# A change to a kernel

A Trainium2 kernel in raw Bass. Each change is traced through the code before it is run; then its result is given, and at the end why.

## The inputs

From the reference program:

~~~python
D_MODEL = 1024
BATCH = 1
SEQ = 256
DEPTH = 1
DEC_BATCH = 8
DEC_SEQ = 1
PAST_LEN = 2048
PAGE_SIZE = 128
N_META = 16
N_HEADS = 8
Q_RANK = 256
KV_RANK = 256
NOPE_DIM = 64
ROPE_DIM = 32
QK_DIM = NOPE_DIM + ROPE_DIM
V_DIM = D_MODEL // N_HEADS
ROPE_BASE = 10000.0
ATTN_SCALE = 1.0 / math.sqrt(QK_DIM)
POOL_WIDTH = D_MODEL // 2
POOL_WINDOWS = (2, 4, 8, 16)
N_POOL_GROUPS = len(POOL_WINDOWS)
POOL_GROUP = POOL_WIDTH // N_POOL_GROUPS
POOL_OUT_GROUP = D_MODEL // N_POOL_GROUPS
POOL_HIST = max(POOL_WINDOWS) - 1
N_EXPERTS = 32
TOP_K = 4
D_FF = D_MODEL
SWIGLU_LIMIT = 7.0
SWIGLU_ALPHA = 1.702
MOE_BLOCK = 128
Q_BLOCK = 128
EPS = 1e-6
IN_COLS = Q_RANK + KV_RANK + ROPE_DIM + POOL_WIDTH + 2 * D_MODEL
kernel_name = 'mla_pool_moe_hybrid_step'
~~~

The reference program's inputs, by name, type and shape:

~~~text
x_prompt: float32 [1, 256, 1024]
x_sample: float32 [8, 1, 1024]
cache_ckv: float32 [1, 160, 128, 256]
cache_krope: float32 [1, 160, 128, 32]
state_pool: float32 [1, 8, 15, 512]
page_table: int32 [8, 16]
meta_tokens: float32 [16, 1024]
norm1_g: float32 [1, 1024]
w_in: float32 [1, 1024, 3104]
q_norm_g: float32 [1, 256]
w_uq: float32 [1, 256, 768]
kv_norm_g: float32 [1, 256]
w_uk: float32 [1, 8, 64, 256]
w_uv: float32 [1, 8, 256, 128]
w_pool: float32 [1, 4, 128, 256]
pool_scale: float32 [1, 1024]
w_out: float32 [1, 1024, 1024]
norm2_g: float32 [1, 1024]
w_router: float32 [1, 1024, 32]
b_router: float32 [1, 32]
w_gate_up: float32 [1, 32, 1024, 2048]
b_gate_up: float32 [1, 32, 2048]
w_down: float32 [1, 32, 1024, 1024]
b_down: float32 [1, 32, 1024]
final_norm_g: float32 [1024]
~~~

## The kernel

This version passes the check below. Parts that the changes do not touch are left out, as marked.

~~~python
from contextlib import ExitStack
import concourse.bass as bass
from concourse import mybir
F32 = mybir.dt.float32
I32 = mybir.dt.int32
U32 = mybir.dt.uint32
ALU = mybir.AluOpType
ACT = mybir.ActivationFunctionType
AX = mybir.AxisListType
P = 128
D = 1024
KD = D // P
SEQ, META, NB = 256, 16, 8
LP = META + SEQ
T = LP + NB
ROWS_IN = (P, P, T - 2 * P)
NT = len(ROWS_IN)
LAST = LP - 2 * P
K0 = META + P
TM = SEQ + NB
ROWS = (P, P, NB)
QT = SEQ // P
H = 8
C = 256
CT = C // P
R = 32
NO = 64
QK = NO + R
PW = 512
G = 4
HIST = 15
PAGES, PAGE, PAST = 16, 128, 2048
NE = 32
SL = 64
CAP = SL - NB
NP = NE // 2
PASSES = -(-SEQ // CAP)
SCALE = (NO + R) ** -0.5
EPS = 1e-6
LIMIT, ALPHA = 7.0, 1.702
QKV = 2 * C + R
SLOT = 4096
NSLOT = 10
NLOW = 6
EXTRA = (4, 5, 6, 7, 8, 9)
NBUF = 3
NEG = -1.0e30
ARENA = 55200
SCRATCH = 8192
CONST = {}
_at = 0
FRONT = (("rope", T), ("rope0", T), ("fold", P), ("fold_hi", P), ("mask1", LP), ("invcnt", G * 16),
# ... lines 53 to 56 left out
NCONST = _at
VECS = 2 * KD + 2 * CT
def build(nc, a, o):
    with ExitStack() as ctx:
        def sem(name):
            return ctx.enter_context(nc.semaphore(name))
        arena = ctx.enter_context(nc.sbuf_tensor("arena", [P, ARENA], F32))
        ps = ctx.enter_context(nc.psum_tensor("ps", [P, 8, 512], F32))
        top = [0]
        def at(start, n):
            return arena[:, start:start + n]
        def take(n):
            start = top[0]
            top[0] += n
            assert top[0] <= ARENA, top[0]
            return start
# ... lines 73 to 97 left out
        TQ = TM + 24
# ... lines 99 to 106 left out
        vals = xn
        h2 = xn
        late0 = start + 2 * D
        start = take(CT * H * NO)
# ... lines 111 to 127 left out
        small = at(take(64), 64)
# ... lines 129 to 165 left out
        def part(n, rows=P):
            scratch[0] += n
            return at(scratch[0] - n, n)[0:rows, :]
# ... lines 169 to 190 left out
        b_gu = at(take(512), 512)
        pick = at(take(QT * P), QT * P).rearrange("p (t u s) -> p t u s", t=QT, u=2)
        pickg = at(take(QT * P), QT * P).rearrange("p (t u s) -> p t u s", t=QT, u=2)
        pick_bias = at(take(P), P)
        rank = at(take(QT * NE), QT * NE).rearrange("p (t e) -> p t e", t=QT)
        assert top[0] <= end
        y_rows = SL + NB
        y_sample = x[0:y_rows, 2, :]
        b_down = x[P - NE:P, 2, :]
        gatesT = y_short[P - NE:P, 0:NT * P].rearrange("p (t n) -> p t n", t=NT)
        pickT = at(hT0 + 4 * D, QT * P).rearrange("p (t n) -> p t n", t=QT)
        assert 4 * D + QT * P <= KD * (T + TQ)
        gate, sgm, up = (at(hT0 + D * j, D) for j in range(3))
        hidT = at(hT0 + 3 * D, D).rearrange("p (j n) -> p j n", j=KD)
        hid, ye = gate, up
# ... lines 206 to 245 left out
        s_merged, x_late, in_xm = sem("s_merged"), sem("x_late"), sem("in_xm")
        pe_wo, x_mid = sem("pe_wo"), sem("x_mid")
        h2_ready, pe_h2T, h2T_act, h2T_dve = (sem(n) for n in ("h2_ready", "pe_h2T", "h2T_act", "h2T_dve"))
        pe_logit, top_ready, e_top, sel_ready, pe_rank, rank_ready, most_ready = (
# ... lines 250 to 256 left out
        pe_pick, pickT_ready, pe_hidT, hidT_act, hidT_dve, pe_down, ye_ready = (
            sem(n) for n in ("pe_pick", "pickT_ready", "pe_hidT", "hidT_act", "hidT_dve", "pe_down", "ye_ready"))
        short_out, gate_kept, comb_half, x_half = (
            sem(n) for n in ("short_out", "gate_kept", "comb_half", "x_half"))
        pe_comb, y_added, y_final = sem("pe_comb"), sem("y_added"), sem("y_final")
        block = ctx.enter_context(nc.Block())
# ... lines 263 to 268 left out
        def _(sp):
# ... lines 270 to 283 left out
            sp.wait_ge(sumsq, 3)
            for t in range(QT):
                sp.dma_start(x[:, t, :], a["x_prompt"][0, P * t:P * t + P, :]).then_inc(in_xm, 16)
            sp.wait_ge(x_late, 1)
# ... lines 288 to 298 left out
            for j in range(4):
                if j == 0:
# ... lines 301 to 303 left out
                    sp.wait_ge(p_sample, G + 1)
                else:
                    sp.wait_ge(pv_done, NB)
                dst = low[j].rearrange("p (k u n) -> p k u n", k=KD, u=2)
# ... lines 308 to 318 left out
            def load(p, c, dst, signal):
                rows, k = (gu_rows, c // 2) if c < 8 else (dn_rows, c // 2 - 4)
                sp.dma_start(dst.unsqueeze(1), rows[:, bass.ds(2 * p + c % 2, 1), k, :]).then_inc(signal, 16)
            def refill(p, r, rounds):
                for c in range(12):
                    i = 12 * r + c
                    if i >= NSLOT:
                        sp.wait_ge(chunk_free, rounds * 60 + i - NSLOT + 2 - i % 2)
                        load(p, c, slot[i % NSLOT], in_chunk[i % NSLOT])
            for c in range(4):
                sp.wait_ge(gab_done, c + 1)
                load(0, c, slot[c], in_chunk[c])
            sp.wait_ge(pe_wo, 2)
            sp.wait_ge(out_small, 176)
            for b in range(4):
# ... lines 334 to 353 left out
            with sp.If(count > CAP):
                sp.wait_ge(chunk_free, 12 * NP)
                with sp.Fori(0, PASSES - 1) as j:
                    with sp.Fori(0, NP) as p:
                        for c in range(12):
                            s = EXTRA[c % 6]
                            sp.wait_ge(chunk_free, (j * NP + p) * 12 + 12 * NP + c - 6 + 2 - c % 2)
                            load(p, c, slot[s], in_chunk[s])
            for t in range(QT):
                sp.wait_ge(y_final, 1 + t)
                sp.dma_start(o["y_p"][0, P * t:P * t + P, :], h2[:, t, :]).then_inc(out_y, 16)
            sp.wait_ge(y_final, 3)
            sp.dma_start(o["y_s"][:, 0, :], x[0:NB, 2, :]).then_inc(out_y, 16)
# ... lines 367 to 370 left out
            def link(ins):
                made[0] += 1
                ins.then_inc(pool_step, 1)
                pool.wait_ge(pool_step, made[0])
            pool.memset(ones, 1.0).then_inc(ones_ready, 1)
            pool.wait_ge(idx_ready, 1)
            def start_cache(b):
                u = b % NBUF
                off = bass.IndirectOffsetOnAxis(ap=idx[:, b:b + 1], axis=0)
                pool.indirect_dma_start(cache_c[u], None, cache_c_rows, off).then_inc(in_cache[u], 16)
                pool.indirect_dma_start(cache_r[u], None, cache_r_rows, off).then_inc(in_cache[u], 16)
# ... lines 382 to 427 left out
        def _(pe):
# ... lines 429 to 433 left out
            for k in range(KD):
                if k >= 4:
                    pe.wait_ge(hT_act if k % 2 == 0 else hT_dve, (k - 4) // 2 + 1)
                for t in range(NT):
                    n = ROWS_IN[t]
# ... lines 439 to 441 left out
            for k in range(KD):
                pe.wait_ge(hT_act if k % 2 == 0 else hT_dve, k // 2 + 1)
                if k % 4 == 0:
                    pe.wait_ge(in_qkv[k // 4], 16)
# ... lines 446 to 455 left out
            for k in range(CT):
                bank = 3 if k == 0 else 4
                if k == 1:
                    pe.wait_ge(zsq_ready, 1)
# ... lines 460 to 519 left out
            for t in range(NT):
                lo, rows = (META + P * t, P) if t < QT else (0, META)
                if t == 2:
                    pe.wait_ge(q_rows_ready, 1)
# ... lines 524 to 547 left out
            def turn_latents(b, u, s):
                for i in range(4):
                    key = cache_c[u][:, (4 * s + i) * C:(4 * s + i + 1) * C]
                    for k in range(CT):
                        m = nc.tensor.transpose(ps[:, 3 * (s % 2) + k, P * i:P * i + P], key[:, P * k:P * k + P], ident)
                m.then_inc(pe_kt, 1)
            def turn_rope(u):
                for s in range(4):
                    m = nc.tensor.transpose(ps[:, 2, P * s:P * s + P], cache_r[u][:, P * s:P * s + P], ident)
                m.then_inc(pe_kt, 1)
            def score(b, u, first):
# ... lines 559 to 561 left out
                for k in range(CT):
                    for s in range(4):
                        if s == 3:
                            pe.wait_ge(kt_act if k == 0 else kt_dve, (4 * b + 4) if k == 0 else (5 * b + 5))
                        mm(ps[32 * s:32 * s + 32, 6, :], qLb[:, u, k, :], keysT[:, k, 512 * s:512 * s + 512],
                           start=(k == 0), stop=False, skip_group_check=True)
# ... lines 568 to 573 left out
            def turn_probs(b, first):
                pe.wait_ge(e_ready, b + 1)
                if not first:
                    pe.wait_ge(pt_ready, b)
                for i in range(4):
                    m = nc.tensor.transpose(ps[:, 7, P * i:P * i + P], probs_s[:, P * i:P * i + P], ident)
                m.then_inc(pe_pt, 1)
            def weigh(b, u, first):
                pe.wait_ge(pt_ready, b + 1)
                if not first:
                    pe.wait_ge(o_ready, b)
                for i in range(4):
                    for s in range(4):
                        m = mm(ps[32 * s:32 * s + 32, 5, 0:C], probsT_s[:, P * i + 32 * s:P * i + 32 * s + 32],
                               cache_c[u][:, (4 * s + i) * C:(4 * s + i + 1) * C], start=(i == 0), stop=(i == 3))
                m.then_inc(pv_done, 1)
# ... lines 590 to 615 left out
            def merge_stage(h):
                if h:
                    pe.wait_ge(y_merged, h)
                if h == 0:
                    pe.wait_ge(merge_in, 1)
                    for k in range(3):
                        n = P if k < 2 else R
                        mm(ps[0:NB, 6, 0:64], ones[0:n, 0:NB], qk_new[0:n, 64 * k:64 * k + 64],
                           start=(k == 0), stop=(k == 2))
# ... lines 625 to 656 left out
            def keys(h):
                if h >= 2:
                    pe.wait_ge(k_ready, h)
                for k in range(CT):
                    m = mm(ps[0:NO, 0, 0:LP], w_ukT[:, k, NO * h:NO * h + NO], cT[:, k, 0:LP],
                           start=(k == 0), stop=(k == CT - 1))
                m.then_inc(pe_k, 1)
            def score_head(h):
                pe.wait_ge(k_ready, h + 1)
                if h:
                    pe.wait_ge(s_masked, h)
                k = kT[:, h % 2, :]
                mm(ps[:, 1, 0:K0], qT[:, h, 0:P], k[:, 0:K0], start=True, stop=True)
                mm(ps[:, 1, K0:K0 + LP], qT[:, h, P:2 * P], k[:, 0:LP], start=True, stop=True).then_inc(pe_s, 1)
            w_out = [low[4 + n].rearrange("p (k n) -> p k n", k=KD) for n in range(2)]
            def project(t, n, bank):
                pe.wait_ge(in_wo[n], 16)
                for k in range(KD):
                    if k == KD - 1:
                        pe.wait_ge(y_merged, H)
                        pe.wait_ge(a_merged, H)
                    m = mm(ps[:, bank, :], mT[:, k, P * t:P * t + P], w_out[n][:, k, :],
                           start=(k == 0), stop=(k == KD - 1))
                m.then_inc(pe_wo, 1)
            pe.wait_ge(kT_rope, 2)
            keys(0)
            score_head(0)
            for h in range(H):
# ... lines 685 to 712 left out
                E = probs[:, h % 2, :]
# ... lines 714 to 722 left out
                ET = probsT[:, h % 2, :]
# ... lines 724 to 736 left out
            for k in range(KD):
                for n in range(2):
                    r = 64 * (k % 2) + 32 * n
                    m = mm(ps[r:r + 32, 2, :], mT[:, k, SEQ:TQ], w_out[n][:, k, :], start=(k < 2), stop=(k >= KD - 2))
            m.then_inc(pe_wo, 1)
            project(0, 1, 1)
            def keep_warm(n, bank=6):
                for _ in range(n):
                    mm(ps[:, bank, :], ident, ident.unsqueeze(1).to_broadcast([P, 4, P]), start=True, stop=True)
            def turn_h2(t, j, banks):
                n = ROWS[t]
                pe.wait_ge(h2_ready, 1 + j)
                for k in range(KD):
                    m = nc.tensor.transpose(ps[:, banks[k // 4], P * (k % 4):P * (k % 4) + n],
                                            h2[0:n, t, P * k:P * k + P], ident[0:n, 0:n])
                    if k % 4 == 3:
                        m.then_inc(pe_h2T, 1)
            def logits(t, j):
                pe.wait_ge(h2T_act, j + 1)
                pe.wait_ge(h2T_dve, j + 1)
                for k in range(KD):
                    m = mm(ps[0:ROWS[t], 7, NE * t:NE * t + NE], hT[:, k, P * t:P * t + ROWS[t]], w_rt[:, k, :],
                           start=(k == 0), stop=(k == KD - 1))
                m.then_inc(pe_logit, 1)
            pe.wait_ge(short_out, 1)
            mm(ps[0:NB, 3, :], const["fold64"][:, 32:32 + NB], y_short, start=True, stop=True)
            mm(ps[0:NB, 2, :], const["fold64"][:, 0:NB], y_short, start=True, stop=True).then_inc(pe_wo, 1)
            project(1, 0, 4)
            turn_h2(0, 0, (0, 1))
# ... lines 766 to 780 left out
            pe.wait_ge(sel_ready, 1)
            for t in range(QT):
                for s in range(t + 1):
                    mm(ps[:, 5, NE * t:NE * t + NE], const["before"] if s == t else ones, sel[:, s, :],
                       start=(s == 0), stop=(s == t))
            for s in range(QT):
                m = mm(ps[0:1, 5, NE * QT:NE * QT + NE], ones[:, 0:1], sel[:, s, :], start=(s == 0), stop=(s == QT - 1))
            m.then_inc(pe_rank, 1)
            keep_warm(1)
            pe.sem_inc(pe_comb, 1)
            def gather(count):
                pe.wait_ge(pick_ready, count)
                for k in range(KD):
                    for t in range(QT):
                        m = mm(ps[:, 6 + k // 4, P * (k % 4):P * (k % 4) + P], h2[:, t, P * k:P * k + P],
                               pick[:, t, :, :].rearrange("p u s -> p (u s)"), start=(t == 0), stop=(t == QT - 1))
                m.then_inc(pe_gather, 1)
            def uses(s):
                return 12 * NP // NSLOT + (s < 12 * NP % NSLOT)
            def ring(r, rounds):
                def chunk(c):
                    i = 12 * r + c
                    s = i % NSLOT
                    pe.wait_ge(in_chunk[s], rounds * 96 + 16 * (i // NSLOT + 1))
                    return slot[s]
                return chunk
            def extra_ring(m):
                def chunk(c):
                    s = EXTRA[c % 6]
                    pe.wait_ge(in_chunk[s], m * 32 + 16 * (uses(s) + c // 6 + 1))
                    return slot[s]
                return chunk
            def pair(n, chunk, extra, ahead, first=False, last=False):
                if extra:
                    gather(n + 1)
                pe.wait_ge(xg_ready, n + 1)
                pe.wait_ge(pickg_ready, n + 1)
                for t in range(QT):
                    m = nc.tensor.transpose(ps[:, 7, P * t:P * t + P], pickg[:, t, :, :].rearrange("p u s -> p (u s)"),
                                            ident)
# ... lines 821 to 826 left out
                for c in range(4):
                    w = [chunk(2 * c + e).rearrange("p (k b n) -> p k b n", k=2, b=4) for e in range(2)]
                    order = ([(kk, b) for b in (0, 2, 1, 3) for kk in range(2)] if c == 3 else
                             [(kk, b) for kk in range(2) for b in range(4)])
                    for j, (kk, b) in enumerate(order):
# ... lines 832 to 839 left out
                    if c == 0:
                        pe.wait_ge(in_bias, 80)
                        for b in range(4):
                            q = slice(32 * b, 32 * b + NE)
                            mm(ps[:, b, :], pick_bias[q, :], b_gu[q, :], start=False, stop=False,
                               skip_group_check=True)
                        if last:
                            pe.wait_ge(sample_added, NP)
                            pe.wait_ge(pickT_ready, n + 1)
                            pe.wait_ge(y_added, 2 * n + 2)
                            for u in range(2):
                                half = slice(512 * u, 512 * u + 512)
                                mm(ps[0:NB, 6 + u, :], const["fold64"][0:y_rows, 0:NB], y_sample[:, half],
                                   start=True, stop=False, skip_group_check=True)
                                mm(ps[0:NB, 6 + u, :], gatesT[:, 2, 0:NB], b_down[:, half], start=False, stop=False,
                                   skip_group_check=True)
                    if last and c in (1, 2):
                        keep_warm(2, 5)
                if ahead:
                    pe.wait_ge(pickT_ready, n + 1)
                    gather(n + 2)
                pe.wait_ge(gate_ready, 2 * n + 2)
                pe.wait_ge(y_added, 2 * n + 2)
                for u in range(2):
                    pe.wait_ge(hid_ready, 2 * n + u + 1)
                    for j in range(4):
                        m = nc.tensor.transpose(ps[:, 4 + u, P * j:P * j + P],
                                                hid[:, 512 * u + P * j:512 * u + P * j + P], ident)
                    m.then_inc(pe_hidT, 1)
                for c in range(2):
                    pe.wait_ge(hidT_act if c == 0 else hidT_dve, n + 1)
                    if first and c == 1:
                        pe.wait_ge(in_bias, 80)
                        pe.wait_ge(gate_kept, 3)
                        pe.wait_ge(hid_ready, 2 * n + 2)
                        for t in range(2):
                            for u in range(2):
                                mm(ps[:, 2 + 2 * t + u, :], gatesT[:, t, :], b_down[:, 512 * u:512 * u + 512],
                                   start=True, stop=False, skip_group_check=True)
                    w = [chunk(8 + 2 * c + e).rearrange("p (k u n) -> p k u n", k=4, u=2) for e in range(2)]
                    order = ([(kk, u) for u in range(2) for kk in range(4)] if c == 1 else
                             [(kk, u) for kk in range(4) for u in range(2)])
                    for j, (kk, u) in enumerate(order):
                        for e in range(2):
                            m = mm(ps[SL * e:SL * e + SL, u, :], hidT[:, 4 * c + kk, SL * e:SL * e + SL],
                                   w[e][:, kk, u, :], start=(c == 0 and kk == 0), stop=(c == 1 and kk == 3),
                                   skip_group_check=True)
                            if j == 7:
                                m.then_inc(chunk_free, 1)
                        if c == 1 and j == 3:
                            m.then_inc(pe_down, 1)
                pe.wait_ge(pickT_ready, n + 1)
                pe.wait_ge(ye_ready, 2 * n + 1)
                pe.wait_ge(hid_ready, 2 * n + 2)
                for t in range(2):
                    m = mm(ps[:, 2 + 2 * t, :], pickT[:, t, :], ye[:, 0:512], start=not first, stop=True,
                           skip_group_check=first)
                    if last:
                        m.then_inc(comb_half, 1)
                pe.wait_ge(ye_ready, 2 * n + 2)
                for t in range(2):
                    m = mm(ps[:, 3 + 2 * t, :], pickT[:, t, :], ye[:, 512:D], start=not first, stop=True,
                           skip_group_check=first)
                    m.then_inc(pe_comb, 1)
                if last:
                    for u in range(2):
                        m = mm(ps[0:NB, 6 + u, :], own_gate[0:y_rows, :], ye[0:y_rows, 512 * u:512 * u + 512],
                               start=False, stop=True, skip_group_check=True)
                    m.then_inc(pe_wo, 1)
            gather(1)
            pair(0, ring(0, 0), False, True, first=True)
            with pe.Fori(0, 2) as g:
                for r in range(1, 6):
                    pair(g * 5 + r, ring(r, g), False, True)
            for r in range(1, 6):
                pair(10 + r, ring(r, 2), False, r < 5, last=r == 5)
            pe.wait_ge(most_ready, 1)
            count = pe.value_load(most_i[0:1, 0:1], min_val=0, max_val=T)
            with pe.If(count > CAP):
                with pe.Fori(0, PASSES - 1) as j:
                    with pe.Fori(0, NP) as p:
                        pair(j * NP + p + NP, extra_ring(j * NP + p), True, False)
        @block.scalar
        def _(act):
            def copy(out, in_):
                return act.activation(out, in_, ACT.Copy)
            for r0, name, n in ((0, "norm1_g", KD), (KD, "pool_scale", KD), (2 * KD, "q_norm_g", CT),
                                (2 * KD + CT, "kv_norm_g", CT)):
                act.dma_start(vrow[r0:r0 + n, :], a[name].rearrange("l (k p) -> (l k) p", p=P)).then_inc(in_vec, 16)
            act.dma_start(pt, a["page_table"].rearrange("(a b) s -> a (b s)", a=1).to_broadcast([P, NB * PAGES])
                          ).then_inc(in_pt_g2, 16)
            act.wait_ge(in_x, 80)
            act.wait_ge(x_zero, 1)
            for t in (0, 2):
                n = ROWS_IN[t]
                act.activation(x[0:n, t, :], x_in[0:n, t, :], ACT.Square, accum_out=small[0:n, t:t + 1]
                               ).then_inc(sumsq, 1)
            act.wait_ge(meansq, 1)
            act.activation(small[:, 8:8 + NT], small[:, 4:4 + NT], ACT.Sqrt).then_inc(root, 1)
            act.wait_ge(pe_vec, 1)
            copy(vecT, ps[:, 7, 0:VECS]).then_inc(vec_ready, 1)
            act.wait_ge(vec_ready, 1)
            for k in range(0, KD, 2):
                act.wait_ge(pe_hT, k + 1)
                act.activation(hT[:, k, :], ps[:, k % 4, 0:T], ACT.Copy, scale=vecT[:, k:k + 1]).then_inc(hT_act, 1)
            for j in range(4):
                act.wait_ge(z_copied, j + 1)
                act.activation(zsq[:, j, :], zT[:, j, :], ACT.Square).then_inc(zsq_ready, 1)
            for k in range(CT):
                act.wait_ge(pe_ukT, k + 1)
                copy(w_ukT[:, k, :], ps[:, 3 + k, :]).then_inc(ukT_ready, 1)
            for j in range(2):
                act.wait_ge(meansq, 2 + j)
                act.activation(r_bc[:, j, :], r_bc[:, j, :], ACT.Sqrt).then_inc(root, 1)
            act.wait_ge(pe_hist, 1)
            copy(s_ext[:, :, :, 0:HIST], ps[:, 5, :].rearrange("p (g n) -> p g n", g=G)[:, :, 0:NB * HIST]
                 .rearrange("p g (b t) -> p g b t", b=NB)).then_inc(hist_ready, 1)
            act.wait_ge(pe_kr, 1)
            copy(krT, ps[:, 0, 0:T]).then_inc(kr_ready, 1)
            act.wait_ge(kr_ready, 1)
            for u in range(2):
                copy(kT[NO:P, u, :], krT[NO:P, 0:LP]).then_inc(kT_rope, 1)
            for g in range(G):
                act.wait_ge(pe_p, g + 1)
                copy(p_ext[:, g, 16:16 + LP], ps[:, 6 + g % 2, 0:LP]).then_inc(p_prompt, 1)
            act.wait_ge(pe_ql, 1)
            copy(q_rows, ps[:, 7, :]).then_inc(q_rows_ready, 1)
            for j in range(6):
                act.wait_ge(pe_v, j + 1)
                rows = P if j < 4 else META
                copy(vals[0:rows, j // 2, 512 * (j % 2):512 * (j % 2) + 512], ps[0:rows, 1 + j % 4, :]
                     ).then_inc(v_ready, 1)
            def exponents(b):
                act.wait_ge(s_max, 2 * b + 2)
                act.activation(probs_s, ps[:, 6, :], ACT.Exp, bias=small[:, 12:13], scale=SCALE,
                               accum_out=small[:, 14:15]).then_inc(e_ready, 1)
            def take_probs(b):
                act.wait_ge(pe_pt, b + 1)
                copy(probsT_s, ps[:, 7, :]).then_inc(pt_ready, 1)
            def take_out(b, one):
                act.wait_ge(pv_done, b + 1)
                copy(o_part[:, one, :].rearrange("p b c -> p (b c)"), ps[:, 5, 0:C]).then_inc(o_ready, 1)
            def batch(b, count):
                if count != 0:
                    act.wait_ge(s_done, b)
                    exponents(b - 1)
                for s in range(4):
                    act.wait_ge(pe_kt, 5 * b + (1, 2, 4, 5)[s])
                    copy(keysT[:, 0, 512 * s:512 * s + 512], ps[:, 3 * (s % 2), :]).then_inc(kt_act, 1)
                    if count != 0:
                        if s == 1:
                            take_probs(b - 1)
                        if s == 2:
                            take_out(b - 1, slice(0, 1) if count == 1 else bass.ds(b - 1, 1))
            batch(0, 0)
            batch(1, 1)
# ... lines 996 to 1001 left out
            for h in range(H):
# ... lines 1003 to 1006 left out
                for j, (lo, hi) in enumerate(((0, K0), (K0, K0 + LP))):
                    e = probs[:, h % 2, lo:hi]
                    act.activation(e, e, ACT.Exp, bias=small[:, 20 + j:21 + j], scale=SCALE,
                                   accum_out=small[:, 24 + j:25 + j]).then_inc(p_exp, 1)
                if h == 0:
                    act.wait_ge(merge_in, 2)
# ... lines 1013 to 1031 left out
            act.dma_start(norm2_g, a["norm2_g"].to_broadcast([P, D])).then_inc(in_pt_g2, 16)
            def take_h2T(t, j, bank):
                act.wait_ge(pe_h2T, 2 * j + 1)
                copy(hT[:, 0:4, P * t:P * t + ROWS[t]],
                     ps[:, bank, :].rearrange("p (k n) -> p k n", k=4)[:, :, 0:ROWS[t]]).then_inc(h2T_act, 1)
            act.wait_ge(pe_wo, 2)
            copy(y_short, ps[:, 2, :]).then_inc(short_out, 1)
            for j, (t, bank) in enumerate(((0, 0), (2, 2), (1, 4))):
                n = ROWS[t]
                if j == 2:
                    for i, (tt, bb) in enumerate(((0, 0), (2, 2))):
                        take_h2T(tt, i, bb)
                act.wait_ge(x_mid, (4, 4, 6)[j])
                act.activation(h2[0:n, t, :], x[0:n, t, :], ACT.Square, accum_out=small[0:n, t:t + 1]
                               ).then_inc(sumsq, 1)
                act.wait_ge(meansq, 4 + j)
                act.activation(small[0:n, 8 + t:9 + t], small[0:n, 4 + t:5 + t], ACT.Sqrt).then_inc(root, 1)
            take_h2T(1, 2, 4)
            act.wait_ge(top_ready, 1)
            act.activation(rt[:, 1, :, :], rt[:, 0, :, :], ACT.Exp).then_inc(e_top, 1)
            def take_gathered(count):
                act.wait_ge(pe_gather, count)
                copy(xg.rearrange("p k (u s) -> p k u s", u=2)[:, :, :, NB:SL],
                     ps[:, 6:8, :].rearrange("p b (k u s) -> p (b k) u s", k=4, u=2)[:, :, :, NB:SL]
                     ).then_inc(xg_ready, 1)
            def pair(n, extra, ahead, first=False, last=False):
                if extra:
                    take_gathered(n + 1)
                act.wait_ge(pe_pick, n + 1)
                act.wait_ge(pe_comb, 2 * n + 1)
                copy(pickT, ps[:, 7, 0:QT * P].rearrange("p (t n) -> p t n", t=QT)).then_inc(pickT_ready, 1)
                if first:
                    copy(gatesT, ps[P - NE:P, 4, 0:NT * P].rearrange("p (t n) -> p t n", t=NT))
                    for u in range(2):
                        q = slice(SL * u, SL * u + SL)
                        copy(sample_gate[q, :], ps[q, 4, 4 * P - NE:4 * P].rearrange("p (e u) -> p u e", u=2)[:, u, :]
                             ).then_inc(gate_kept, 1)
                for u in range(2):
                    half_row = slice(512 * u, 512 * u + 512)
                    act.wait_ge(gate_ready, 2 * n + u + 1)
                    act.activation(sgm[:, half_row], gate[:, half_row], ACT.Sigmoid, scale=ALPHA
                                   ).then_inc(sgm_ready, 1)
                act.wait_ge(pe_hidT, 2 * n + 1)
                copy(hidT[:, 0:4, :], ps[:, 4, :].rearrange("p (j n) -> p j n", j=4)).then_inc(hidT_act, 1)
                if ahead:
                    take_gathered(n + 2)
                if last:
                    act.activation(small[:, 48:49], small[:, 49:50], ACT.Sqrt)
                for u in range(2):
                    if u == 0:
                        act.wait_ge(pe_down, n + 1)
                    else:
                        act.wait_ge(chunk_free, n * 12 + 12)
                    copy(ye[:, 512 * u:512 * u + 512], ps[:, u, :]).then_inc(ye_ready, 1)
            act.wait_ge(rank_ready, 1)
            act.wait_ge(out_small, 176)
            act.wait_ge(h2T_dve, NT)
            copy(xg.rearrange("p k (u s) -> p k u s", u=2)[:, :, :, 0:NB],
                 hT[:, :, SEQ:TM].unsqueeze(2).to_broadcast([P, KD, 2, NB])).then_inc(gate_kept, 1)
            take_gathered(1)
            pair(0, False, True, first=True)
            with act.Fori(1, NP - 1) as p:
                pair(p, False, True)
            act.wait_ge(most_ready, 1)
            count = act.value_load(most_i[0:1, 0:1], min_val=0, max_val=T)
            pair(NP - 1, False, False, last=True)
            def first_halves(half):
                for t in range(QT):
                    if half is not None:
                        act.wait_ge(half, t + 1)
                    act.activation(h2[:, t, 0:512], x[:, t, 0:512], ACT.Square, accum_out=small[:, t:t + 1]
                                   ).then_inc(sumsq, 1)
            first_halves(x_half)
            with act.If(count > CAP):
                with act.Fori(0, PASSES - 1) as j:
                    with act.Fori(0, NP) as p:
                        pair(j * NP + p + NP, True, False)
                act.wait_ge(y_added, 2 * NP * PASSES + 2)
                first_halves(None)
                act.wait_ge(meansq, 8)
            for t in range(NT):
                n = ROWS[t]
                if t < QT:
                    act.wait_ge(y_added, 2 * NP + 1 + t)
                    act.activation(h2[:, t, 512:D], x[:, t, 512:D], ACT.Square, accum_out=small[:, 50 + t:51 + t]
                                   ).then_inc(act_step, 1)
                    act.wait_ge(meansq, 7)
                else:
                    act.wait_ge(pe_wo, 7)
                    act.activation(x[0:n, t, :], ps[0:n, 6:8, :].rearrange("p b n -> p (b n)"), ACT.Square,
                                   accum_out=small[0:n, 50 + t:51 + t]).then_inc(act_step, 1)
                act.wait_ge(act_step, t + 1)
                act.activation(small[0:n, 8 + t:9 + t], small[0:n, 50 + t:51 + t], ACT.Sqrt,
                               bias=small[0:n, 4 + t:5 + t], scale=1.0 / D).then_inc(root, 1)
        @block.vector
        def _(dve):
            steps = [0]
            def link(ins):
                steps[0] += 1
                ins.then_inc(dve_step, 1)
                dve.wait_ge(dve_step, steps[0])
            link(dve.memset(small, 1.0))
            dve.memset(x[:, 2, :], 0.0).then_inc(x_zero, 1)
            dve.wait_ge(in_x, 80)
            dve.tensor_tensor_reduce(x[:, 1, :], x_in[:, 1, :], x_in[:, 1, :], 1.0, 0.0, ALU.mult, ALU.add,
                                     small[:, 1:2]).then_inc(sumsq, 1)
            dve.wait_ge(sumsq, 3)
            dve.tensor_scalar(small[:, 4:4 + NT], small[:, 0:NT], 1.0 / D, EPS, ALU.mult, ALU.add
                              ).then_inc(meansq, 1)
            dve.wait_ge(root, 1)
            link(dve.reciprocal(small[:, 16:16 + NT], small[:, 8:8 + NT]))
            for t in range(NT):
                n = ROWS_IN[t]
                dve.tensor_scalar(xn[0:n, t, :], x_in[0:n, t, :], small[0:n, 16 + t:17 + t], None, ALU.mult
                                  ).then_inc(xn_ready, 1)
            dve.memset(x[:, 2, :], 0.0).then_inc(x_late, 1)
            dve.wait_ge(in_pt_g2, 16)
            dve.wait_ge(in_const, 16)
            link(dve.tensor_tensor(pt_own, pt.rearrange("p (b s) -> p b s", b=NB),
                                   const["page_of"].unsqueeze(1).to_broadcast([P, NB, PAGES]), ALU.mult))
            link(dve.tensor_reduce(page, pt_own, AX.X, ALU.add))
            dve.tensor_scalar(idx, page, 8.0, const["mod8"], ALU.mult, ALU.add).then_inc(idx_ready, 1)
            dve.wait_ge(vec_ready, 1)
            for k in range(1, KD, 2):
                dve.wait_ge(pe_hT, k + 1)
                dve.tensor_scalar(hT[:, k, :], ps[:, k % 4, 0:T], vecT[:, k:k + 1], None, ALU.mult).then_inc(hT_dve, 1)
            for j in range(4):
                dve.wait_ge(pe_z, j + 1)
                dve.tensor_copy(zT[:, j, :], ps[:, 4 + j, 0:T]).then_inc(z_copied, 1)
            dve.wait_ge(pe_z, 5)
            dve.tensor_tensor(kr_cs[0:2 * R, :], ps[0:2 * R, 0, 0:T], const["rope0"][0:2 * R, :], ALU.mult
                              ).then_inc(kr_rot, 1)
            for j in range(2):
                dve.wait_ge(pe_stat, j + 1)
                dve.tensor_scalar(r_bc[:, j, :], ps[:, 1 + j, 0:T], 1.0 / C, EPS, ALU.mult, ALU.add
                                  ).then_inc(meansq, 1)
            for j in range(2):
                dve.wait_ge(root, 2 + j)
                dve.reciprocal(r_bc[:, j, :], r_bc[:, j, :]).then_inc(r_ready, 1)
            dve.wait_ge(r_ready, 2)
            dve.wait_ge(z_copied, 4)
# ... lines 1173 to 1207 left out
            def maxima(b, one):
                dve.wait_ge(s_done, b + 1)
                dve.tensor_reduce(stats[:, 0, one], ps[:, 6, :], AX.X, ALU.max).then_inc(s_max, 1)
                dve.wait_ge(s_max, 2 * b + 1)
                dve.tensor_scalar(small[:, 12:13], stats[:, 0, one], -SCALE, None, ALU.mult).then_inc(s_max, 1)
            def sums(b, one):
                dve.wait_ge(e_ready, b + 1)
                dve.tensor_copy(stats[:, 1, one], small[:, 14:15]).then_inc(sum_kept, 1)
            def batch(b, u, count):
                one = slice(b, b + 1) if count is not None else bass.ds(b, 1)
                before = slice(0, 1) if count == 1 else bass.ds(b - 1, 1)
                if count != 0:
                    maxima(b - 1, before)
# ... lines 1221 to 1250 left out
            def by_slot(row):
                return row.rearrange("p (s h) -> p s h", s=4)[:, :, 0:H]
# ... lines 1253 to 1304 left out
            for h in range(H):
                E = probs[:, h % 2, :]
# ... lines 1307 to 1345 left out
            def add_half(t, n, bank, count):
                dve.wait_ge(pe_wo, count)
                xr = x[0:ROWS[t], t, 512 * n:512 * n + 512]
                dve.tensor_tensor(xr, xr, ps[0:ROWS[t], bank, :], ALU.add).then_inc(x_mid, 1)
            def scale_rows(t, j):
                n = ROWS[t]
                dve.wait_ge(sumsq, 4 + j)
                dve.tensor_scalar(small[0:n, 4 + t:5 + t], small[0:n, t:t + 1], 1.0 / D, EPS, ALU.mult, ALU.add
                                  ).then_inc(meansq, 1)
                dve.wait_ge(root, 4 + j)
                link(dve.reciprocal(small[0:n, 16 + t:17 + t], small[0:n, 8 + t:9 + t]))
                natural = [v.rearrange("p (q k) -> p q k", k=KD) for v in (x[0:n, t, :], norm2_g[0:n, :])]
                dve.scalar_tensor_tensor(out=h2[0:n, t, :].rearrange("p (k q) -> p q k", k=KD), in0=natural[0],
                                         scalar=small[0:n, 16 + t:17 + t], in1=natural[1], op0=ALU.mult, op1=ALU.mult
                                         ).then_inc(h2_ready, 1)
            def take_h2T(t, j, bank):
                dve.wait_ge(pe_h2T, 2 * j + 2)
                dve.tensor_copy(hT[:, 4:8, P * t:P * t + ROWS[t]],
                                ps[:, bank, :].rearrange("p (k n) -> p k n", k=4)[:, :, 0:ROWS[t]]
                                ).then_inc(h2T_dve, 1)
# ... lines 1366 to 1409 left out
            dve.wait_ge(pe_rank, 1)
            pr = ps[:, 5, 0:QT * NE].rearrange("p (t e) -> p t e", t=QT)
            dve.scalar_tensor_tensor(out=rank, in0=pr, scalar=1.0, in1=sel[:, 0:QT, :], op0=ALU.add, op1=ALU.mult
                                     ).then_inc(rank_ready, 1)
            dve.wait_ge(rank_ready, 1)
            def choose_bias(p):
                dve.tensor_scalar(pick_bias, const["slot_of"], const["expert_of"][:, p], None, ALU.is_equal)
            def choose(experts, count, first):
                iota = const["iota"][:, first].unsqueeze(1).unsqueeze(1).to_broadcast([P, QT, 2, SL])
                dve.tensor_tensor(pick, iota, rank[:, :, experts].unsqueeze(3).to_broadcast([P, QT, 2, SL]),
                                  ALU.is_equal).then_inc(pick_ready, 1)
                dve.wait_ge(pick_ready, count)
                dve.tensor_tensor(pickg, pick, gates[:, 0:QT, experts].unsqueeze(3).to_broadcast([P, QT, 2, SL]),
                                  ALU.mult).then_inc(pickg_ready, 1)
            def pair(p, n, extra, first, ahead, last=False):
                if ahead:
                    dve.wait_ge(pe_gather, n + 1)
                    dve.wait_ge(pe_pick, n + 1)
                    choose(bass.ds(2 * p + 2, 2), n + 2, first)
                if extra:
                    choose_bias(bass.ds(p, 1))
                    choose(bass.ds(2 * p, 2), n + 1, first)
                for u in range(2):
                    at_u = slice(512 * u, 512 * u + 512)
                    if u == 0:
                        dve.wait_ge(pe_gu, n + 1)
                    else:
                        dve.wait_ge(chunk_free, n * 12 + 8)
                    dve.tensor_scalar(gate[:, at_u], ps[:, u, :], LIMIT, None, ALU.min).then_inc(gate_ready, 1)
                    dve.tensor_scalar(up[:, at_u], ps[:, 2 + u, :], LIMIT, -LIMIT, ALU.min, ALU.max
                                      ).then_inc(up_ready, 1)
                    dve.wait_ge(gate_ready, 2 * n + u + 1)
                    dve.wait_ge(up_ready, 4 * n + 2 * u + 1)
                    dve.scalar_tensor_tensor(out=up[:, at_u], in0=up[:, at_u], scalar=1.0, in1=gate[:, at_u],
                                             op0=ALU.add, op1=ALU.mult).then_inc(up_ready, 1)
                    dve.wait_ge(up_ready, 4 * n + 2 * u + 2)
                    dve.wait_ge(sgm_ready, 2 * n + u + 1)
                    natural = [v[:, at_u].rearrange("p (q k) -> p q k", k=4) for v in (up, sgm)]
                    dve.tensor_tensor(hid[:, at_u].rearrange("p (k q) -> p q k", k=4), *natural, ALU.mult
                                      ).then_inc(hid_ready, 1)
                if ahead:
                    choose_bias(bass.ds(p + 1, 1))
                dve.wait_ge(pe_hidT, 2 * n + 2)
                dve.tensor_copy(hidT[:, 4:8, :], ps[:, 5, :].rearrange("p (j n) -> p j n", j=4)
                                ).then_inc(hidT_dve, 1)
                if last:
                    for t in range(QT):
                        dve.wait_ge(comb_half, t + 1)
                        dve.tensor_tensor(x[:, t, 0:512], x[:, t, 0:512], ps[:, 2 + 2 * t, :], ALU.add
                                          ).then_inc(x_half, 1)
                    for t in range(QT):
                        dve.wait_ge(pe_comb, 2 * n + t + 2)
                        dve.tensor_tensor(x[:, t, 512:D], x[:, t, 512:D], ps[:, 3 + 2 * t, :], ALU.add
                                          ).then_inc(y_added, 1)
                    return
                if not extra:
                    dve.wait_ge(gate_kept, 3)
                    dve.wait_ge(ye_ready, 2 * n + 2)
                    own = sample_gate[0:y_rows, p:p + 1] if isinstance(p, int) else sample_gate[0:y_rows, bass.ds(p, 1)]
                    dve.scalar_tensor_tensor(out=y_sample, in0=ye[0:y_rows, :], scalar=own, in1=y_sample,
                                             op0=ALU.mult, op1=ALU.add).then_inc(sample_added, 1)
                dve.wait_ge(y_added, 2 * n + 2)
                for t in range(QT):
                    dve.wait_ge(pe_comb, 2 * n + t + 2)
                    dve.tensor_tensor(x[:, t, :], x[:, t, :],
                                      ps[:, 2 + 2 * t:4 + 2 * t, :].rearrange("p b n -> p (b n)"),
                                      ALU.add).then_inc(y_added, 1)
            dve.sem_inc(y_added, 2)
            choose_bias(slice(0, 1))
            choose(slice(0, 2), 1, slice(0, SL))
            link(dve.tensor_reduce(most[0:1, 0:1], ps[0:1, 5, QT * NE:QT * NE + NE], AX.X, ALU.max))
            dve.tensor_copy(most_i[0:1, 0:1], most[0:1, 0:1]).then_inc(most_ready, 1)
            with dve.Fori(0, NP - 1) as p:
                pair(p, p, False, slice(0, SL), True)
            dve.wait_ge(gate_kept, 3)
            dve.tensor_scalar(own_gate[0:y_rows, :], const["fold64"][0:y_rows, 0:NB], sample_gate[0:y_rows, NP - 1:NP],
                              None, ALU.mult).then_inc(sample_added, 1)
            dve.wait_ge(most_ready, 1)
            count = dve.value_load(most_i[0:1, 0:1], min_val=0, max_val=T)
            pair(NP - 1, NP - 1, False, slice(0, SL), False, last=True)
            def means(count):
                dve.wait_ge(sumsq, count)
                dve.tensor_scalar(small[:, 4:6], small[:, 0:2], 1.0 / D, EPS, ALU.mult, ALU.add).then_inc(meansq, 1)
            link(dve.memset(small[:, 6:7], EPS))
            means(8)
            with dve.If(count > CAP):
                with dve.Fori(0, PASSES - 1) as j:
                    with dve.Fori(0, NP) as p:
                        pair(p, j * NP + p + NP, True, bass.ds((j + 1) * SL, SL), False)
                dve.wait_ge(y_added, 2 * NP * PASSES + 2)
                means(10)
            dve.wait_ge(in_final, 16)
            for t in range(NT):
                n = ROWS[t]
                dve.wait_ge(root, 7 + t)
                link(dve.reciprocal(small[0:n, 16 + t:17 + t], small[0:n, 8 + t:9 + t]))
                last = x[0:n, t, :] if t < QT else ps[0:n, 6:8, :].rearrange("p b n -> p (b n)")
                out = h2[0:n, t, :] if t < QT else x[0:n, t, :]
                dve.scalar_tensor_tensor(out=out, in0=last, scalar=small[0:n, 16 + t:17 + t],
                                         in1=final_g[0:n, :], op0=ALU.mult, op1=ALU.mult).then_inc(y_final, 1)
INS = ("x_prompt", "x_sample", "cache_ckv", "cache_krope", "state_pool", "page_table", "meta_tokens", "norm1_g",
       "w_in", "q_norm_g", "w_uq", "kv_norm_g", "w_uk", "w_uv", "w_pool", "pool_scale", "w_out", "norm2_g",
       "w_router", "b_router", "w_gate_up", "b_gate_up", "w_down", "b_down", "final_norm_g")
OUTS = (("y_p", (1, SEQ, D)), ("y_s", (NB, 1, D)), ("ckv_p", (1, 1, LP, C)), ("krope_p", (1, 1, LP, R)),
        ("pool_p", (1, 1, HIST, PW)), ("ckv_s", (1, NB, 1, C)), ("krope_s", (1, NB, 1, R)),
        ("pool_s", (1, NB, HIST, PW)))
def constants():
    import numpy as np
    c = np.zeros((P, NCONST), np.float32)
    def put(name, value):
        start, n = CONST[name]
        c[:, start:start + n] = value
    row = np.arange(P)[:, None]
    pos = np.concatenate([np.arange(LP), np.full(NB, PAST)]).astype(np.float32)
    inv = (np.float32(10000.0) ** (-np.arange(R // 2, dtype=np.float32) / np.float32(R // 2))).astype(np.float32)
    angle = pos[None, :] * inv[:, None]
    cos, sin = np.cos(angle), np.sin(angle)
    put("ident", np.eye(P))
    put("rope", np.concatenate([np.ones((NO, T)), cos, cos, sin, sin]))
    put("rope0", np.concatenate([cos, cos, sin, sin, np.zeros((NO, T))]))
    put("fold", (row % R == np.arange(P) % R) & (row < 2 * R))
    put("fold_hi", (row % R == np.arange(P) % R) & (row >= NO))
    put("slot_of", np.arange(P) // SL)
    put("expert_of", row % NE - 2 * np.arange(NP))
    put("before", row < np.arange(P))
    slot = np.arange(PASSES * SL)
    put("iota", np.where(slot % SL < NB, -1, slot // SL * CAP + slot % SL - NB + 1))
    put("mask1", np.where(np.arange(LP) <= META + P + row, 0.0, NEG))
    put("fold64", row % SL == np.arange(P) % SL)
    put("headsel", row % R == np.arange(H))
    put("diag", np.arange(NB * H) // H == row)
    put("invcnt", 1.0 / np.minimum(np.repeat(2 << np.arange(G), 16), np.tile(np.arange(16), G) + 1))
    put("mod8", row % 8)
    put("page_of", row // 8 == np.arange(PAGES))
    put("block", row // R == np.arange(4))
    return c
def kernel(**inputs):
    import numpy as np
    import concourse.bacc as bacc
    from concourse.bass_utils import run_bass_kernel_spmd
    nc = bacc.Bacc("TRN2", target_bir_lowering=False, num_devices=1,
                   dynamic_dma_scratch_size=SCRATCH)
    arrays, a = {}, {}
    for name in INS:
        v = np.ascontiguousarray(inputs[name])
        arrays[f"in_{name}"] = v
        a[name] = nc.dram_tensor(f"in_{name}", v.shape, mybir.dt.from_np(v.dtype), kind="ExternalInput").ap()
    arrays["in_consts"] = constants()
    a["consts"] = nc.dram_tensor("in_consts", (P, NCONST), F32, kind="ExternalInput").ap()
    o = {name: nc.dram_tensor(f"out_{name}", shape, F32, kind="ExternalOutput").ap() for name, shape in OUTS}
    build(nc, a, o)
    r = run_bass_kernel_spmd(nc, [arrays], core_ids=[0]).results[0]
    return tuple(r[f"out_{name}"] for name, _ in OUTS)
~~~

## The check

Each version is built for the chip and then run in the instruction-level simulator with its race detector on. The run must end, and the outputs must be finite and agree with the reference within bounds. A version can fail by a data race, a semaphore race, a deadlock, NaN or inf, wrong values, a read of memory that it has not written, or a refusal by the build. The simulator fills memory that was never written with NaN and refuses most reads of bytes that still belong to an earlier tile.

## Change 1, to the kernel above

~~~diff
--- before.py
+++ after.py
@@ -916,6 +916,7 @@
             pe.wait_ge(most_ready, 1)
             count = pe.value_load(most_i[0:1, 0:1], min_val=0, max_val=T)
             with pe.If(count > CAP):
+                pe.wait_ge(x_half, 3)
                 with pe.Fori(0, PASSES - 1) as j:
                     with pe.Fori(0, NP) as p:
                         pair(j * NP + p + NP, extra_ring(j * NP + p), True, False)
@@ -1099,7 +1100,7 @@
                 for t in range(QT):
                     if half is not None:
                         act.wait_ge(half, t + 1)
-                    act.activation(h2[:, t, 0:512], x[:, t, 0:512], ACT.Square, accum_out=small[:, t:t + 1]
+                    act.activation(sgm[:, 512 * t:512 * t + 512], x[:, t, 0:512], ACT.Square, accum_out=small[:, t:t + 1]
                                    ).then_inc(sumsq, 1)
             first_halves(x_half)
             with act.If(count > CAP):
@@ -1492,18 +1493,22 @@
                 dve.tensor_scalar(small[:, 4:6], small[:, 0:2], 1.0 / D, EPS, ALU.mult, ALU.add).then_inc(meansq, 1)
             link(dve.memset(small[:, 6:7], EPS))
             means(8)
+            sample_sum = ps[0:NB, 6:8, :].rearrange("p b n -> p (b n)")
             with dve.If(count > CAP):
+                dve.wait_ge(pe_wo, 7)
+                dve.tensor_copy(x[0:NB, 2, :], sample_sum).then_inc(x_half, 1)
                 with dve.Fori(0, PASSES - 1) as j:
                     with dve.Fori(0, NP) as p:
                         pair(p, j * NP + p + NP, True, bass.ds((j + 1) * SL, SL), False)
                 dve.wait_ge(y_added, 2 * NP * PASSES + 2)
+                link(dve.tensor_copy(sample_sum, x[0:NB, 2, :]))
                 means(10)
             dve.wait_ge(in_final, 16)
             for t in range(NT):
                 n = ROWS[t]
                 dve.wait_ge(root, 7 + t)
                 link(dve.reciprocal(small[0:n, 16 + t:17 + t], small[0:n, 8 + t:9 + t]))
-                last = x[0:n, t, :] if t < QT else ps[0:n, 6:8, :].rearrange("p b n -> p (b n)")
+                last = x[0:n, t, :] if t < QT else sample_sum
                 out = h2[0:n, t, :] if t < QT else x[0:n, t, :]
                 dve.scalar_tensor_tensor(out=out, in0=last, scalar=small[0:n, 16 + t:17 + t],
                                          in1=final_g[0:n, :], op0=ALU.mult, op1=ALU.mult).then_inc(y_final, 1)
~~~

### Trace

1. The diff in order.
   - PE: `pe.wait_ge(x_half, 3)` at the head of the overflow `If`.
   - ACT: in `first_halves`, the Square output moves from `h2[:, t, 0:512]` to `sgm[:, 512*t:512*t+512]`. The `accum_out` and `sumsq` are unchanged.
   - DVE: the name `sample_sum` for `ps[0:NB, 6:8, :]`.
   - DVE in the `If`: a wait `pe_wo` 7, a copy of banks 6-7 to `x[0:NB, 2, :]` raising `x_half`, and after the passes a linked copy back to PSUM.
   - DVE at the end: `last` uses the name.

2. Does the new `sgm` write hit a live read? `sgm` is `hT0 + D` to `hT0 + 2D`. For t=0 and t=1 the writes cover columns 0-511 and 512-1023. The last reader is DVE's `hid` multiply of pair 15. PE waits `hid_ready, 2*n+2` = 32 before the matmuls that raise `comb_half`. DVE waits `comb_half` 1 before raising `x_half` 1, and ACT waits for that. Both halves of `sgm` are therefore read before ACT overwrites either. `gate`/`hid`, `up`/`ye` and `hidT` occupy the other D-wide ranges.

3. What about the old contents of `h2[:, t, 0:512]`, which ACT no longer overwrites? DVE's final instruction writes all of `h2[0:n, t, :]` itself. PE's last gather read `h2`; ACT waited `pe_gather` in `take_gathered`, and later raised `root`, on which DVE waits at 7+t. The order PE read, then DVE write, holds. Nobody read the discarded squares.

4. Can the added increment confuse `x_half`? DVE raises it to 1 and 2 in the last pair, and to 3 only in the branch. ACT waits 1 and 2. DVE reaches the third increment after `means(8)` waits `sumsq` 8: 3 from the input, 3 from the h2 rows, 2 from `first_halves`. By then ACT has passed both waits. Value 3 has one source.

5. Is `pe_wo` 7 the right value for the save? The printed increments are row-2 product 2, `project(0, 1, 1)` 3, the fold 4, `project(1, 0, 4)` 5, and the last pair's `own_gate` matmul; the intermediate one lies in omitted lines. ACT's tail reads the same bytes after the same value 7. The last increment is on the second `own_gate` matmul, and the Trainium skill states that matmuls complete in program order (TensorE page), so banks 6 and 7 are both final.

6. Does the save overwrite something live in `x[0:8, 2, :]`? It is part of `y_sample`, whose last reader is the `fold64` matmul in chunk 0 of the last pair, earlier than `pe_wo` 7. `b_down` is rows 96-127. Extra pairs skip the `not extra` update and the first/last bias matmuls, so the saved rows stay intact through 64 extra pairs (PASSES = 5, minus one, times 16).

7. May PE or ACT touch banks 6-7 during the save? PE's next write is `gather(17)`, behind `x_half` 3, which completes with the copy. ACT's next access is `take_gathered(17)`, behind that gather. No collision on bank × quadrant.
   Deadlock? DVE needs `pe_wo` 7 and `sumsq` 8, both produced before PE or ACT enters its branch. With count at most CAP, neither wait is executed.

8. Copy back: DVE first waits `y_added` 2·16·5+2 = 162, exactly 2 plus 80 pairs × 2. The final pair's combine on PE waited `pickT_ready`, so ACT's bank-7 read is over; its gathered read preceded `xg_ready`. PE has no later work in those banks. The copy is linked, then `means(10)` raises `meansq` to 8: 1+2+3+1+1. ACT waits 8 before reading PSUM and squaring into `x[0:8, 2, :]`, so both the DVE write and its SBUF read are done.

9. Are the operands legal? Both copies are fp32, one PSUM side each; 1024 contiguous words cross two adjacent banks, as the existing VectorE reads do. The PSUM page allows 4-byte VectorE writes, which leave `has_written` alone, and no matmul follows.

10. Second use of `sgm`, in the branch: the Sigmoid of pair 16 waits `gate_ready`, raised by DVE after `sumsq` 8, so Square completed. `first_halves(None)` waits `y_added` 162, past every `hid` read. `small[:, 0:2]` was read by `means(8)` before that too.

11. Does anything omitted live in `sgm`, such as `final_g`? The allocation of `final_g` is left out. Its printed use is after the extra pairs, which rewrite `sgm` anyway; no printed line places it there.

12. Every printed dependency closes. The riskiest access is ACT's Square into `sgm` after pair 15; the chain `hid_ready` 32, `comb_half`, `x_half` closes it, and `x_half` 3 protects the save. The forecast is a pass, with remaining doubt in omitted placements and the builder's view of the two-bank PSUM write.

Verdict before the run: it passes the check (chance of passing: 90 in 100).

### Result

The version deadlocked.

~~~text
DeadlockException: Deadlock detected!
simulate(): machine quiescent with 10 timeline(s) still parked — deadlock:
  Core 0: DVE waits for an instruction of its own.
  The program has branches, so an instruction said to be still to come may never run.
  Core 0: DVE is stuck at I-5818 (TensorScalarPtr, kernel.py:1513): dve_step (Sem141) is 122 and must be >= 123. DVE I-5820 (Reciprocal, kernel.py:1510) would add 1, but comes 1 instruction after this wait, on the same engine; 1 more instruction would add to it.
  Core 0: PE is stuck at I-5836 (EventSemaphore): barrier_Pool_Activation_PE_DVE_SP_release (Sem97) is 0 and must be >= 1. PL I-5843 (EventSemaphore) would add 4, but comes 1 instruction after I-5842, where PL is stuck.
  Core 0: SP is stuck at I-839 (DMACopy, kernel.py:364): y_final (Sem255) is 0 and must be >= 1. DVE I-5818 (TensorScalarPtr, kernel.py:1513) would add 1, but DVE is stuck at it; 2 more instructions would add to it.
  Core 0: ACT is stuck at I-5834 (EventSemaphore, just after kernel.py:1125): barrier_Pool_Activation_PE_DVE_SP_release (Sem97) is 0 and must be >= 1. PL I-5843 (EventSem
~~~

## Trying a fix

DVE is stuck in the final loop: `dve_step` is 122 and must be 123. `y_final` is 0, so this is t = 0, whose own reciprocal has already added; the named Reciprocal is that of t = 1. SP only waits for `y_final`, and PE is at a closing barrier; ACT's line is cut. The added `link(dve.tensor_copy(sample_sum, ...))` sits inside `dve.If(count > CAP)`. `link` raises `steps[0]` once while the code is built, but the increment happens only if the branch runs. With the branch skipped, every later linked wait asks for one too many. A repair can keep branch increments out of the count that `link` keeps, and complete the copy before `means(10)`. `x_half` serves: value 3 is already branch-only, and nothing after the branch waits on it. No other printed `link` call lies in a runtime branch or loop.

~~~diff
--- before.py
+++ after.py
@@ -1502,5 +1502,6 @@
                         pair(p, j * NP + p + NP, True, bass.ds((j + 1) * SL, SL), False)
                 dve.wait_ge(y_added, 2 * NP * PASSES + 2)
-                link(dve.tensor_copy(sample_sum, x[0:NB, 2, :]))
+                dve.tensor_copy(sample_sum, x[0:NB, 2, :]).then_inc(x_half, 1)
+                dve.wait_ge(x_half, 4)
                 means(10)
             dve.wait_ge(in_final, 16)
~~~

With the branch skipped, the final loop's linked waits match their increments again. With it taken, `x_half` reaches 4 only after `y_added` 162, hence after PE has passed its wait for 3, and the wait for 4 completes the restore before `meansq` 8. The new risk is small: one more increment on a shared semaphore. The chain of the redirected `sgm` squares closes in the printed code. Chance of passing: 92 in 100.

The patched version passed the check.

The run confirms that the linked waits match again when the branch is skipped. The failing run had skipped it too, so with the same inputs the save, PE's wait for `x_half` 3, the restore and the wait for 4 rest on reading the code. The patch cures the fault and gives up no part of the change; the patched version was not run on a chip. The printed lines show no second place to mend.

## Why change 1 failed

A wait value fixed while the program is built must be reached on each path that leads to the wait. `link` takes its value from `steps[0]`, which knows nothing of the runtime `If`. Before the change the printed `link` calls stood outside runtime branches and loops.

A chip would hang as well whenever the branch is skipped. That follows from the code; the Trainium skill's page on debugging hangs names unsatisfiable semaphore waits as a cause.

The trace in hindsight. Step 8 went wrong. It said "The copy is linked" and treated that as ordering only, as if `link` were safe wherever it stands, though its definition is printed. Step 7 asked about deadlock and answered that with count at most CAP "neither wait is executed". It looked at the waits that the branch skips, and not at the waits after it, whose values the branch had changed. The wait for `sumsq` 8, which the step had just named, is executed on both paths: `means(8)` stands before the `If`. That slip did no harm, because `sumsq` reaches 8 on both paths.

Step 3 ended with "Nobody read the discarded squares". That is false for the kernel before the change when the branch is taken. There the gathers of the extra pairs read `h2[:, t, 0:512]`, and `gather(17)` waits for a `pick_ready` that DVE raises only after `sumsq` 8, so they read the squares in place of the rows. Moving the squares to `sgm` keeps those rows intact. This did not cause the deadlock.

Step 12 said "Every printed dependency closes" and left its doubt to omitted placements and the two-bank write. The linked waits after a skipped branch did not close, and the lines that show it are printed. The printed extra `pair` path on DVE shows the safe form: it contains no `link` and uses absolute counts on semaphores such as `y_added`.

Step 10 holds: the first `gate_ready` of an extra pair follows `means(8)`, and `y_added` 162 comes after every `hid` multiply. The count of `meansq` to 8 in step 8 also holds. The runs do not contradict the memory orders traced in steps 2 to 7, but those of the save inside the branch were not exercised.

To carry over. When a change puts a helper that advances a build-time counter inside a runtime branch, work out the semaphore on the path that skips the branch and compare it with the first absolute wait after the branch.
